# A change to a kernel

A Trainium2 kernel in Tile for eight cores. Each change is traced through the code before it is run; then its result is given, and at the end why.

## The inputs

From the reference program:

~~~python
D_MODEL = 1024
BATCH = 1
SEQ = 1024
DEPTH = 1
DN_HEAD_DIM = 128
DN_WIDTH = D_MODEL // 2
DN_HEADS = DN_WIDTH // DN_HEAD_DIM
SHORT_CONV = 4
GLA_VAL_DIM = 128
GLA_WIDTH = D_MODEL - DN_WIDTH
GLA_HEADS = GLA_WIDTH // GLA_VAL_DIM
GLA_KEY_DIM = GLA_VAL_DIM // 2
GLA_GATE_RANK = 16
GLA_TAU = 16.0
MIX_WIDTH = DN_WIDTH + GLA_WIDTH
IN_SPLITS = (DN_WIDTH, DN_WIDTH, DN_WIDTH, DN_WIDTH, DN_HEADS, DN_HEADS,
             GLA_HEADS * GLA_KEY_DIM, GLA_HEADS * GLA_KEY_DIM, GLA_WIDTH, GLA_WIDTH, GLA_GATE_RANK)
IN_WIDTH = sum(IN_SPLITS)
CHUNK = 64
D_FF = 2816
FFN_CONV = 3
ALPHA = (2.0 * DEPTH) ** 0.25
BETA_INIT = (8.0 * DEPTH) ** -0.25
EPS = 1e-6
kernel_name = "hybrid_deltanet_gla_convffn_deepnorm_adaln"
_first_inputs = setup_float32
_narrow_inputs = setup_float32
~~~

The reference program's inputs, by name, type and shape, before any split over the cores:

~~~text
x: bfloat16 [1, 1024, 1024]
c: bfloat16 [1, 1024]
ln0_g: bfloat16 [1024]
ln0_b: bfloat16 [1024]
w_ada: bfloat16 [1, 1024, 6144]
b_ada: bfloat16 [1, 6144]
w_in: bfloat16 [1, 1024, 3608]
dn_conv: bfloat16 [1, 4, 1536]
dn_a_log: bfloat16 [1, 4]
dn_dt_bias: bfloat16 [1, 4]
dn_norm_g: bfloat16 [1, 128]
gla_w_gate2: bfloat16 [1, 16, 256]
gla_b_gate: bfloat16 [1, 256]
gla_norm_g: bfloat16 [1, 128]
w_o: bfloat16 [1, 1024, 1024]
ln1_g: bfloat16 [1, 1024]
ln1_b: bfloat16 [1, 1024]
ffn_w_up: bfloat16 [1, 1024, 5632]
ffn_conv: bfloat16 [1, 3, 5632]
ffn_conv_b: bfloat16 [1, 5632]
ffn_w_down: bfloat16 [1, 2816, 1024]
ln2_g: bfloat16 [1, 1024]
ln2_b: bfloat16 [1, 1024]
~~~

## The kernel

This version passes the check below. Parts that the changes do not touch are left out, as marked.

~~~python
import numpy as np
import ml_dtypes
import concourse.bass as bass
from concourse import mybir
from concourse.libnrt import PhysicalAddress, get_dma_mask_from_physical, logical_to_physical_core_id
BF = mybir.dt.bfloat16
F32 = mybir.dt.float32
AF = mybir.ActivationFunctionType
ALU = mybir.AluOpType
AX = mybir.AxisListType
GROUPS = [list(range(8))]
ALPHA = 2.0 ** 0.25
EPS = 1e-6
NFF = 22
def input_shard_spec():
    r8 = ("core_a", "core_b", "hbm")
    hd = ("core_b", "hbm")
    return {
        "c": (None, r8),
        "w_ada": (None, r8, None),
        "dn_a_log": (None, hd),
        "gla_w_gate2": (None, None, hd),
        "gla_b_gate": (None, hd),
    }
LIMIT = 206 * 1024
LIFE = {
    "cf": (0, 1), "sumB": (4, 4), "xxx": (0, 0), "st": (0, 0), "mv": (0, 0), "hst": (0, 0), "lnv": (0, 0), "rs": (0, 0), "th": (0, 0), "sumA": (0, 0), "t8": (0, 0), "hTh": (0, 1), "rhs2": (0, 2), "brow": (0, 1), "yd": (0, 1), "spd": (0, 1), "junk2": (4, 4), "tb": (4, 5), "sso": (4, 4), "ft": (4, 4), "ftl": (4, 4), "st2": (7, 7), "y2": (7, 7),  "id0": (0, 9), "dum": (0, 0), "acs": (0, 0), "cb": (0, 7), "wupA": (0, 6), "wupB": (1, 6), "wdn": (5, 7), "wo": (4, 5),
    "r0T": (0, 5), "zg": (3, 4), "g2b": (0, 9), "b2b": (0, 9), "gtb": (0, 9),
    "wada": (0, 3), "xs": (0, 0), "xh": (0, 0), "xn": (0, 0), "xnh": (0, 0), "xr": (0, 4), "hT": (0, 4),
    "v1": (0, 0), "v2": (0, 0), "v3": (0, 4), "wqkv": (0, 1), "wgqk": (0, 3), "wzvg": (0, 4), "wgt": (0, 0),
    "ng": (0, 4), "diag": (0, 3), "gT": (0, 1), "ya": (0, 0), "sp": (0, 1), "laU": (0, 1), "dec": (0, 1),
    "dinc": (0, 4), "dstr": (0, 2), "E1": (0, 1), "E2": (0, 3), "E3": (0, 3), "E4": (0, 3), "pre": (0, 3),
    "KT": (1, 4), "QT": (1, 4), "K": (1, 3), "Q": (1, 4), "V": (1, 3), "vg": (0, 4), "sz": (0, 1),
    "qdm": (0, 4), "qd": (0, 4), "qg": (0, 4), "kdm": (0, 4), "gkT": (0, 3), "gkd": (0, 3), "gat": (0, 4),
    "Sx": (1, 4), "gS": (1, 3), "gSb": (1, 4), "sq": (1, 2), "sqT": (1, 2), "szv": (3, 4), "ez": (3, 3), "orow": (3, 4), "dfT": (3, 4), "gSin": (2, 4), "rxg": (2, 4), "kd": (1, 3), "vk": (1, 3), "deG": (1, 4),
    "N": (2, 2), "att": (2, 4), "SP": (3, 4), "rx": (3, 4), "Sin": (2, 4), "junk": (4, 4), "oz": (4, 4),
    "send": (4, 4), "recv": (2, 5), "oT": (4, 5), "dgt": (0, 0),
    "vv": (5, 5), "ony": (5, 5), "mean": (5, 5), "msq": (5, 5), "var": (5, 5), "rstd": (5, 5), "xc": (5, 5), "xt": (5, 6),
    "h1": (5, 6), "x1T": (5, 7), "act": (6, 7), "x1": (7, 7), "y2": (7, 7), "fin": (7, 8), "allo": (6, 8),
    "X4": (2, 3), "u": (3, 4), "nw": (3, 4), "AT": (3, 3), "QeT": (3, 4), "QPT": (3, 4),
}
def _consts():
    i = np.arange(128)
    r, c = i[:, None], i[None, :]
# ... lines 45 to 51 left out
    ident = np.eye(128, dtype=np.float32)
    def bd(k):
        return ((r // k) == (c // k)).astype(np.float32)
    masks = [ident, up, (r < c).astype(np.float32), bd(8)]
    for k in (8, 16, 32, 64):
        masks.append(-(bd(2 * k) - bd(k)) * up)
    b16 = np.concatenate(masks, axis=1).astype(ml_dtypes.bfloat16)
    fl = np.zeros((8, 128, 2), np.float32)
    for p in range(8):
        fl[p, :, 0] = 1.0 if p >= 4 else 0.0
        fl[p, :, 1] = 1.0 if p > 0 else 0.0
    return f32, b16, fl
def _route(arm, src, dst):
    base = arm.logical - arm.logical % 8
    a, b = (logical_to_physical_core_id(base + r, arm.pa.node_id) for r in (src, dst))
    p = PhysicalAddress.from_phys(b)
    return p.pnc, arm.pa.rid, get_dma_mask_from_physical(a, b)
def kernel(tc, ins, outs):
# ... lines 70 to 80 left out
    with tc.sbuf_pool(name="pers", bufs=1) as P, tc.psum_pool(name="ps", bufs=4) as PP:
        placed = []
        def ps(dt=F32, tag="mm"):
            return PP.tile([128, 2048 // (4 if dt == F32 else 2)], dt, name=tag, tag=tag)
        def pf(dt=F32):
            return ps(dt, "fl")
        def sb(name, shape, dt=BF, life=None):
            b, d = life or LIFE.get(name, (0, 9))
            n = 1
            for v_ in shape[1:]:
                n *= v_
            n = -(-n * (4 if dt == F32 else 2) // 64) * 64
            off = 0
            for o_, sz_, b_, d_ in sorted(placed):
                if b <= d_ and b_ <= d and off + n > o_ and o_ + sz_ > off:
                    off = o_ + sz_
            assert off + n <= LIMIT, (name, off, n, sorted(placed))
            placed.append((off, n, b, d))
            return P.tile(shape, dt, name=name, offset=off)
        cf = sb("cf", [128, 768], F32)
        cb = sb("cb", [128, 8, 128])
        ident = sb("id0", [128, 128])[:]
        flag = sb("flag", [128, 2], F32)
        U, LG, ONE = cf[:, 0:128], cf[:, 128:256], cf[:, 256:384]
        UMU = cf[:, 384:640]
        LG16 = cf[:, 640:768]
        m_inc, m_str, m_bd8 = cb[:, 1, :], cb[:, 2, :], cb[:, 3, :]
        halfm = sb("halfm", [128, 8], F32)
        halfp = sb("halfp", [128, 4], F32)
        epst = sb("epst", [128, 1], F32)
# ... lines 111 to 113 left out
        wo = sb("wo", [128, 8, 1024])
        r0T = sb("r0T", [128, 8, 160])
        zg = sb("zg", [128, 4, 2, 128])
# ... lines 117 to 120 left out
        modB = sb("modB", [128, 32], F32)
        def after(inst, others):
            inst = getattr(inst, "ins", inst)
            for o_ in others:
                tc.add_manual_dep(inst, getattr(o_, "ins", o_).name, mybir.DependencyInfo(mybir.DependencyClass.NoSync, mybir.DependencyReason.DATA), reason="table order")
        def table(name, others):
            after(nc.scalar.preload_act_table_set(name), others)
        exps, silus = [], []
# ... lines 129 to 134 left out
        v1 = sb("v1", [64, 128])
        v1b = sb("v1b", [108, 128], life=(0, 0))
        v2 = sb("v2", [88, 128])
        v3 = sb("v3", [44, 128])
# ... lines 139 to 145 left out
        alog = sb("alog", [128, 1])
        ng = sb("ng", [128, 2, 128])
        q1, q2 = nc.sync, nc.scalar
        def rows(name):
            return ins[name].rearrange("o (j p) -> (o j) p", p=128) if len(ins[name].shape) == 2 else ins[name].rearrange("(j p) -> j p", p=128)
        nc.gpsimd.memset(halfm[:], -0.5)
        nc.gpsimd.memset(halfp[:], 0.5)
        nc.gpsimd.memset(epst[:], EPS)
        onm = sb("onm", [128, 128])
        nc.gpsimd.memset(onm[:], 1.0)
        dum = sb("dum", [128, 512])
        nc.vector.memset(dum[:], 0.0)
        nc.gpsimd.dma_start(out=v1[0:48, :], in_=rows("b_ada"))
        nc.gpsimd.dma_start(out=v1[48:56, :], in_=rows("ln0_g"))
        nc.gpsimd.dma_start(out=v1[56:64, :], in_=rows("ln0_b"))
        nc.gpsimd.dma_start(out=v1b[0:8, :], in_=rows("ln1_g"))
        nc.gpsimd.dma_start(out=v1b[8:16, :], in_=rows("ln1_b"))
# ... lines 163 to 176 left out
        q2.dma_start(out=ident, in_=id_d[:, :])
        def warm(n, src=None):
            pt = pf()
            for _ in range(n):
                nc.tensor.matmul(pt[:], dum[:, 0:128], dum[:] if src is None else src, start=True, stop=True)
# ... lines 182 to 186 left out
        with tc.manual_schedule(engines={mybir.EngineType.PE, mybir.EngineType.DVE, mybir.EngineType.Activation}):
# ... lines 188 to 200 left out
            lnv = sb("lnv", [128, 4], F32)
            def act_stats(src, n, mean, ssq, sm):
                nc.scalar.activation(acs[0:n, :], src, AF.Identity, accum_out=sm)
                nc.scalar.activation(mean, sm, AF.Copy, scale=-1.0 / 1024)
                nc.scalar.activation(acs[0:n, :], src, AF.Square, bias=mean, accum_out=ssq)
# ... lines 206 to 209 left out
            def ada(j0, j1, name, gate, gate2=None):
# ... lines 211 to 219 left out
                with tc.collective(replica_groups=GROUPS, shared_outs=[every[:]], sems=1) as cc:
                    cc.remote_dma_broadcast_einops(every[:], mine[:], remote_sem=cc.sems[0], repeat="R p f -> S p R f")
                    if gate is not None:
                        nc.gpsimd.tensor_copy(gate, mine[:, 0:1])
                    cc.wait_inc(cc.sems[0], 16, acquire=[every[:]])
                return every
            for c in range(2):
# ... lines 227 to 270 left out
            def trn(c):
                for k in range(8):
                    nc.tensor.transpose(ptk[k // 2][:, (k % 2) * 512 + c * 128:(k % 2) * 512 + (c + 1) * 128], xn[:, c, k * 128:(k + 1) * 128], ident)
# ... lines 274 to 301 left out
            hTh = sb("hTh", [128, 8, 4])
            def bc8(ap, n):
                return ap.unsqueeze(2).to_broadcast((128, 8, n))
            for k in range(8):
# ... lines 306 to 309 left out
            xhT = sb("xhT", [128, 8, 5], F32)
# ... lines 311 to 313 left out
            nc.vector.tensor_tensor(hTh[:, :, 0:3], th[:], bc8(B1[:], 3), op=ALU.add)
        def f4(t):
            return t.rearrange("p c f -> p (c f)")
        def bc4(m, n=128):
            return m.unsqueeze(1).to_broadcast((m.shape[0], 4, n))
# ... lines 319 to 337 left out
        def proj(i):
            pt = pf()
            for k in range(8):
                nc.tensor.matmul(pt[:], wqkv[:, i, k, :], hT[:, k, :], start=k == 0, stop=k == 7)
            if i:
                nc.vector.tensor_copy(pre[:, i, 4:516], pt[:])
            else:
                nc.scalar.copy(pre[:, i, 4:516], pt[:])
        vg = sb("vg", [128, 4, 128])
        sz = sb("szv", [128, 4, 256])
        def gv(c):
            pt = pf()
            for k in range(8):
                nc.tensor.matmul(pt[:, 0:128], hT[:, k, c * 128:(c + 1) * 128], wzvg[:, k, 256:384], start=k == 0, stop=k == 7)
            nc.vector.tensor_copy(vg[:, c, :], pt[:, 0:128])
        def zg_(c):
            pt = pf()
            for k in range(8):
                nc.tensor.matmul(pt[:, 0:256], hT[:, k, c * 128:(c + 1) * 128], wzvg[:, k, 0:256], start=k == 0, stop=k == 7)
            silus.append(nc.scalar.activation(sz[:, c, :], pt[:, 0:256], AF.Silu))
        KT = sb("KT", [128, 512])
        QT = sb("QT", [128, 512])
        K = sb("K", [128, 4, 128])
        Q = sb("Q", [128, 4, 128])
        V = sb("V", [128, 4, 128])
        def convT(i, dT):
            pt = pf()
            for j in range(4):
                nc.tensor.matmul(pt[:], diag[:, 3 * j + i, :], pre[:, i, 1 + j:513 + j], start=j == 0, stop=j == 3)
            silus.append(nc.scalar.activation(dT[:], pt[:], AF.Silu))
        def convR(i, dR):
            pt = pf()
            for c in range(4):
                for j in range(4):
                    nc.tensor.matmul(pt[:, c * 128:(c + 1) * 128], pre[:, i, 1 + j + 128 * c:129 + j + 128 * c], diag[:, 3 * j + i, :], start=j == 0, stop=j == 3)
            silus.append(nc.scalar.activation(f4(dR[:]), pt[:], AF.Silu))
        def rowsT(src, dR, E):
            pt = pf(BF)
            for c in range(4):
                nc.tensor.transpose(pt[:, c * 128:(c + 1) * 128], src[:, c * 128:(c + 1) * 128], ident)
            E(f4(dR[:]), pt[:, 0:512])
# ... lines 379 to 385 left out
        with tc.manual_schedule(engines={mybir.EngineType.PE}):
# ... lines 387 to 471 left out
            N = sb("N", [128, 4, 128])
# ... lines 473 to 480 left out
        def nt(name):
            return sb(name, [128, 4, 128], life=LIFE.get(name, (2, 2)))
        ib = bc4(ident)
        ib2 = ident.unsqueeze(1).to_broadcast((128, 2, 128))
        T = {n: nt(n) for n in ("Nd", "NdT", "INdT", "N2", "A2", "N2T", "A4", "WT", "X0", "XT0", "Z0", "X1", "XT1", "X4")}
# ... lines 486 to 495 left out
        rqs = sb("rqs", [128, 4], F32)
        rk, rq = rn[:, 0, :], rn[:, 1, :]
# ... lines 498 to 502 left out
        nc.gpsimd.tensor_tensor(ri[:], ssn[:, 0, :], rk, op=ALU.mult)
        def mm(g, lhs, rhs, eye=False):
            pt = ps()
            for i in range(2):
                c = 2 * g + i
                o_ = pt[:, i * 128:(i + 1) * 128]
                if eye:
                    nc.tensor.matmul(o_, ident, ident, start=True, stop=False)
                nc.tensor.matmul(o_, lhs[:, c, :], rhs[:, c, :], start=not eye, stop=True)
            return pt[:, 0:256].rearrange("p (c f) -> p c f", f=128)
        def inv(g):
            sl = slice(2 * g, 2 * g + 2)
            A, D = nc.scalar.copy, nc.vector.tensor_copy
            E, F = (A, D) if g == 0 else (D, A)
# ... lines 517 to 552 left out
        qd = sb("qd", [64, 4, 128])
        qg = sb("qg", [64, 4, 128])
# ... lines 555 to 559 left out
        Sx = sb("Sx", [128, 256])
        nc.gpsimd.memset(Sx[:], 0.0)
        gS = sb("gS", [64, 4, 128], F32)
        gSb = sb("gSb", [64, 4, 128])
        def filler():
# ... lines 565 to 574 left out
            for cc_ in range(4):
                nc.tensor.transpose(pt[:, cc_ * 64:(cc_ + 1) * 64], gkT[:, cc_ * 128:(cc_ + 1) * 128], ident[0:64, 0:64])
            nc.vector.tensor_tensor(f4(gkd[:]), pt[:, 0:256], f4(E4[:]), op=ALU.mult)
            yield
        def run(gens):
            while gens:
                for g in list(gens):
                    try:
                        next(g)
                    except StopIteration:
                        gens.remove(g)
        run([inv(0), inv(1)])
        rowsT(KT, K, nc.scalar.copy)
        proj(2)
        convR(2, V)
# ... lines 590 to 592 left out
        for k in range(1, 4):
            q1.dma_start(out=wupA[:, k, :], in_=wup_d[:, k, :])
        nc.gpsimd.tensor_tensor(br[:], beta[:], rk, op=ALU.mult)
        nc.gpsimd.tensor_tensor(rkl[:], rk, eG[:, 4:8], op=ALU.mult)
        nc.gpsimd.tensor_scalar(nbr[:], br[:], -1.0, None, op0=ALU.mult)
        nc.gpsimd.tensor_scalar(rqs[:], rq, 128.0 ** -0.5, None, op0=ALU.mult)
        for c in range(4):
            nc.gpsimd.tensor_scalar(vk[:, c, 128:256], K[:, c, :], eG[:, c:c + 1], None, op0=ALU.mult)
            nc.gpsimd.tensor_scalar(vk[:, c, 0:128], V[:, c, :], ri[:, c:c + 1], None, op0=ALU.mult)
            nc.gpsimd.tensor_scalar(kd[:, c, :], K[:, c, :], rkl[:, c:c + 1], None, op0=ALU.mult)
        for k in range(4):
            q1.dma_start(out=wupB[:, k, :], in_=wup_d[:, 4 + k, :])
        X = T["X4"]
        u = nt("u")
        nw = nt("nw")
        AT = nt("AT")
        QeT = nt("QeT")
        pu = []
        for c in range(4):
            pt = ps()
            nc.tensor.matmul(pt[:, 0:256], X[:, c, :], vk[:, c, :], start=True, stop=True)
            nc.scalar.activation(nw[:, c, :], pt[:, 128:256], AF.Identity, scale=nbr[:, c:c + 1])
            nc.vector.tensor_scalar(u[:, c, :], pt[:, 0:128], br[:, c:c + 1], None, op0=ALU.mult)
            nc.gpsimd.tensor_scalar(deG[:, c, :], ident, eG[:, c:c + 1], None, op0=ALU.mult)
        for c in range(4):
            pt = ps()
            nc.tensor.matmul(pt[:, 0:128], nw[:, c, :], kd[:, c, :], start=True, stop=True)
            nc.vector.scalar_tensor_tensor(AT[:, c, :], ident, eG[:, 8 + c:9 + c], pt[:, 0:128], op0=ALU.mult, op1=ALU.add)
        SP = sb("SP", [128, 3, 256])
# ... lines 622 to 637 left out
        g0a, b0a = sb("g0a", [128, 8], F32), sb("b0a", [128, 8], F32)
# ... lines 639 to 642 left out
        for c in range(4):
            if c:
                nc.gpsimd.tensor_tensor(Pg[:, c:c + 1], Pg[:, c - 1:c], E3[:, c - 1, 127:128], op=ALU.mult)
            else:
                nc.gpsimd.memset(Pg[:, 0:1], 1.0)
        pgs = pf()
        for c in range(4):
            nc.tensor.matmul(pgs[0:64, c * 128:(c + 1) * 128], gkd[:, c, :], vg[:, c, :], start=True, stop=True)
        nc.scalar.copy(gS[:, 0, :], pgs[0:64, 0:128])
        nc.scalar.copy(gSb[:, 0, :], pgs[0:64, 0:128])
        for c in range(1, 4):
            nc.vector.scalar_tensor_tensor(gS[:, c, :] if c < 3 else Sx[0:64, 128:256], gS[:, c - 1, :], E3[:, c, 127:128], pgs[0:64, c * 128:(c + 1) * 128], op0=ALU.mult, op1=ALU.add)
            if c < 3:
                nc.scalar.copy(gSb[:, c, :], gS[:, c, :])
        Sin = sb("Sin", [128, 256])
        nc.gpsimd.memset(Sin[:], 0.0)
        with tc.collective(replica_groups=GROUPS, shared_outs=[Sin[:]], sems=1, alternate_barrier_sems=True) as cc:
            for arm in tc.SwitchCoreId([mybir.EngineType.Pool], n=512):
                me = arm.logical % 8
                if me < 4:
                    pnc, rid, mask = _route(arm, me, me + 4)
                    cc.remote_dma(Sin[:], Sx[:], remote_sem=cc.sems[0], pid=pnc, routing_id=rid, dma_engine_mask=mask)
                else:
                    cc.wait_entry_barrier(synchronizes=[Sin[:]])
                    cc.wait_inc(cc.sems[0], bin(_route(arm, me - 4, me)[2]).count("1"), acquire=[Sin[:]])
        nc.gpsimd.tensor_copy(wo[:, 0, 0:1], Sx[:, 255:256])
        q1.dma_start(out=wo[:], in_=ins["w_o"][0].rearrange("(k p) n -> p k n", p=128))
        pkq = pf()
        for c in range(4):
            cc_ = slice(c * 128, (c + 1) * 128)
            nc.tensor.matmul(pkq[:, cc_], KT[:, cc_], QT[:, cc_], start=True, stop=True)
        for c in range(4):
            nc.vector.scalar_tensor_tensor(att[:, c, :], pkq[:, c * 128:(c + 1) * 128], rk[:, c:c + 1], dinc[:, c, :], op0=ALU.mult, op1=ALU.mult)
        for c in range(4):
            pt = ps()
            nc.tensor.matmul(pt[:, 0:128], Q[:, c, :], deG[:, c, :], start=True, stop=False)
            nc.tensor.matmul(pt[:, 0:128], nw[:, c, :], att[:, c, :], start=False, stop=True)
            (nc.scalar.copy if c % 2 else nc.vector.tensor_copy)(QeT[:, c, :], pt[:, 0:128])
        QPT = nt("QPT")
        for c in range(1, 4):
            pt = ps()
            nc.tensor.matmul(pt[:, 0:128], SP[:, c - 1, 128:256], QeT[:, c, :], start=True, stop=True)
            nc.scalar.copy(QPT[:, c, :], pt[:, 0:128])
        for c in range(4):
            nc.scalar.activation(qg[:, c, :], qd[:, c, :], AF.Identity, scale=Pg[:, c:c + 1])
        for c in range(2):
            zg_(c)
            nc.gpsimd.tensor_tensor(zg[:, c].rearrange("p a f -> p (a f)"), sz[:, c, :], ng[:].rearrange("p a f -> p (a f)"), op=ALU.mult)
        pga = pf()
        p4 = pga[:].rearrange("p (c f) -> p c f", f=128)
        for c in range(4):
            nc.tensor.matmul(p4[0:64, c, :], kdm[:, c, 0:64], qdm[:, c, :], start=True, stop=True)
            nc.tensor.matmul(p4[64:128, c, 64:128], kdm[:, c, 64:128], qdm[:, c, 64:128], start=True, stop=True)
        nc.vector.tensor_tensor(gat[0:64], p4[0:64], m_inc[0:64].unsqueeze(1).to_broadcast((64, 4, 128)), op=ALU.mult)
        nc.vector.tensor_tensor(gat[64:128, :, 64:128], p4[64:128, :, 64:128], m_inc[64:128, 64:128].unsqueeze(1).to_broadcast((64, 4, 64)), op=ALU.mult)
        for c in range(2, 4):
            zg_(c)
            nc.gpsimd.tensor_tensor(zg[:, c].rearrange("p a f -> p (a f)"), sz[:, c, :], ng[:].rearrange("p a f -> p (a f)"), op=ALU.mult)
        table("natural_log_exp_and_others", silus)
        sumB = sb("sumB", [128, 32], F32)
        nc.vector.tensor_reduce(sumB[:], evB[:].rearrange("p r j -> p j r"), axis=AX.X, op=ALU.add)
        nc.vector.tensor_tensor(modB[:], sumB[:], b_adaT[:, 16:48], op=ALU.add)
        gt1, gtf1 = sb("gt1", [128, 8], F32), sb("gtf1", [128, 8], F32)
        S2, B2 = sb("S2", [128, 8], F32), sb("B2", [128, 8], F32)
        tb = sb("tb", [128, 8], F32)
        nc.vector.tensor_scalar(gt1[:], modB[:, 0:8], 1.0, None, op0=ALU.add)
        nc.vector.tensor_scalar(gtf1[:], modB[:, 24:32], 1.0, None, op0=ALU.add)
        sso = sb("sso", [128, 4, 2], F32)
        ft = sb("ft", [128, 4, 2], F32)
        ftl = sb("ftl", [128, 4, 2], F32)
        junk = sb("junk", [128, 2, 128], F32)
        bst = sb("bst", [128, 2, 6], F32, life=(4, 4))
        bmv = sb("bmv", [128, 2, 2], F32, life=(4, 4))
        oz = sb("oz", [128, 4, 256])
        dfT = sb("dfT", [128, 2, 4, 128])
        po = [pf() for _ in range(4)]
        for c in range(4):
            d, g = po[c][:, 0:128], po[c][:, 128:256]
            nc.tensor.matmul(d, att[:, c, :], u[:, c, :], start=True, stop=False)
            if c > 0:
                nc.tensor.matmul(d, QeT[:, c, :], SP[:, c - 1, 0:128], start=False, stop=False)
            nc.tensor.matmul(g, gat[:, c, :], vg[:, c, :], start=False, stop=False)
            if c > 0:
                nc.tensor.matmul(g, qd[:, c, :], gSb[:, c - 1, :], start=False, stop=False)
        for c in range(4):
            d, g = po[c][:, 0:128], po[c][:, 128:256]
            nc.tensor.matmul(d, (QPT if c else QeT)[:, c, :], Sin[:, 0:128], start=False, stop=False)
            nc.tensor.matmul(g, qg[:, c, :], Sin[0:64, 128:256], start=False, stop=True)
            nc.vector.tensor_tensor(oz[:, c, :], po[c][:, 0:256], zg[:, c].rearrange("p a f -> p (a f)"), op=ALU.mult)
            nc.scalar.activation(junk[:, 0, :], d, AF.Square, scale=rqs[:, c:c + 1], accum_out=sso[:, c, 0:1])
            if c % 2:
                nc.scalar.activation(junk[:, 1, :], g, AF.Square, accum_out=sso[:, c, 1:2])
            else:
                nc.vector.bn_stats(bst[:, c // 2, :], g)
                nc.vector.bn_aggr(bmv[:, c // 2, :], bst[:, c // 2, :])
        nc.vector.tensor_tensor(bmv[:, :, 0], bmv[:, :, 0], bmv[:, :, 0], op=ALU.mult)
        nc.vector.tensor_tensor(bmv[:, :, 0], bmv[:, :, 0], bmv[:, :, 1], op=ALU.add)
        nc.vector.tensor_scalar(sso[:, 0:4:2, 1], bmv[:, :, 0], 128.0, None, op0=ALU.mult)
        nc.scalar.activation(f4(ftl[:]), f4(sso[:]), AF.Ln, scale=1.0 / 128, bias=epst[:])
        nc.scalar.activation(f4(ft[:]), f4(ftl[:]), AF.Exp, scale=-0.5)
        nc.vector.tensor_tensor(ft[:, :, 0], ft[:, :, 0], rqs[:], op=ALU.mult)
        for c in range(4):
            nc.vector.tensor_scalar(dfT[:, 0, c, :], ident, ft[:, c, 0:1], None, op0=ALU.mult)
        for c in range(4):
            if c < 3:
                nc.scalar.activation(dfT[:, 1, c, :], ident, AF.Identity, scale=ft[:, c, 1:2])
            else:
                nc.vector.tensor_scalar(dfT[:, 1, c, :], ident, ft[:, c, 1:2], None, op0=ALU.mult)
        pt = ps()
        for _ in range(6):
            nc.tensor.matmul(pt[:], ident, oz[:, 1:3, :].rearrange("p c f -> p (c f)"), start=True, stop=True)
        send = sb("send", [128, 4, 2, 160])
        hal = sb("hal", [128, 2, 32], life=(4, 4))
        recv = sb("recv", [128, 2, 4, 160])
        nc.gpsimd.memset(recv[:, :, :, 128:160], 0.0)
        for j in range(2):
            pt = ps()
            for c in range(4):
                nc.tensor.matmul(pt[:, c * 128:(c + 1) * 128], oz[:, c, j * 128:(j + 1) * 128], dfT[:, j, c, :], start=True, stop=True)
            src = pt[:].rearrange("p (c f) -> p c f", f=128)
            E = nc.vector.tensor_copy if j else nc.scalar.copy
            E(send[:, :, j, 0:128], src)
            E(send[:, 1:4, j, 128:130], src[:, 0:3, 126:128])
            E(hal[:, j, 0:2], src[:, 3, 126:128])
        with tc.collective(replica_groups=GROUPS, shared_outs=[recv[:]], sems=2, alternate_barrier_sems=True) as cc:
            for arm in tc.SwitchCoreId([mybir.EngineType.Pool], n=512):
                me = arm.logical % 8
                b_, hh = me // 4 * 4, me % 4
                loc = 0
                for j in range(2):
                    todo = [(b_ + c, recv[:, j, hh, 0:130 if c else 128], send[:, c, j, 0:130 if c else 128]) for c in range(4)]
                    if b_ == 0:
                        todo.append((4, recv[:, j, hh, 128:130], hal[:, j, 0:2]))
                    for dst, o_, i_ in todo:
                        pnc, rid, mask = _route(arm, me, dst)
                        cc.remote_dma(o_, i_, remote_sem=cc.sems[0], pid=pnc, routing_id=rid, dma_engine_mask=mask, local_sem=cc.sems[1])
                        loc += bin(mask).count("1")
                src_ = [b_ + r for r in range(4)] + ([0, 1, 2, 3] if me == 4 else [])
                cc.wait_inc(cc.sems[0], 2 * sum(bin(_route(arm, r, me)[2]).count("1") for r in src_), acquire=[recv[:]])
                cc.wait_inc(cc.sems[1], loc, acquire_for_writing=[send[:], hal[:]], block_collective=True)
        nc.gpsimd.tensor_copy(wupA[:, 0, 0:1], recv[:, 0, 0, 0:1])
        wgate = nc.gpsimd.tensor_copy(wdn[:, 0, 0:1], recv[:, 0, 0, 0:1])
        q1.dma_start(out=wupA[:, 0, :], in_=wup_d[:, 0, :])
        for k in range(0, NFF, 2):
            q1.dma_start(out=wdn[:, k:k + 2, :], in_=wdn_d[:, k:k + 2, :])
        pr = [pf(BF), pf(BF)]
        for k in range(8):
            nc.tensor.transpose(pr[k % 2][:, k // 2 * 128:k // 2 * 128 + 128], xr[:, k * 128:(k + 1) * 128], ident)
        for k in range(8):
            if k % 2:
                nc.vector.tensor_scalar(r0T[:, k, 0:128], pr[k % 2][:, k // 2 * 128:k // 2 * 128 + 128], g0a[:, k:k + 1], b0a[:, k:k + 1], op0=ALU.mult, op1=ALU.add)
            else:
                nc.scalar.activation(r0T[:, k, 0:128], pr[k % 2][:, k // 2 * 128:k // 2 * 128 + 128], AF.Identity, scale=g0a[:, k:k + 1], bias=b0a[:, k:k + 1])
        tr = sb("tr", [128, 8, 2], F32)
        nc.vector.tensor_tensor(tr[:], xhT[:, :, 3:5], bc8(g0a[:], 2), op=ALU.mult)
        nc.vector.tensor_tensor(r0T[:, :, 128:130], tr[:], bc8(b0a[:], 2), op=ALU.add)
        pcv = ps(BF)
        nc.tensor.transpose(pcv[:, 0:44], v3[:], ident[0:44, 0:44])
        nc.vector.tensor_copy(cv3[:], pcv[:, 0:44])
        nc.vector.tensor_scalar(tb[:], modB[:, 16:24], 1.0, None, op0=ALU.add)
        nc.vector.tensor_tensor(S2[:], g1, tb[:], op=ALU.mult)
        nc.vector.tensor_tensor(tb[:], b1, tb[:], op=ALU.mult)
        nc.vector.tensor_tensor(B2[:], tb[:], modB[:, 8:16], op=ALU.add)
        S2h, B2h = sb("S2h", [128, 8], F32), sb("B2h", [128, 8], F32)
        nc.vector.tensor_scalar(S2h[:], S2[:], flag[:, 1:2], None, op0=ALU.mult)
        nc.vector.tensor_scalar(B2h[:], B2[:], flag[:, 1:2], None, op0=ALU.mult)
        g1a, b1a = sb("g1a", [128, 8], F32), sb("b1a", [128, 8], F32)
        nc.vector.tensor_scalar(g1a[:], g1, ALPHA, None, op0=ALU.mult)
        nc.vector.tensor_scalar(b1a[:], b1, ALPHA, None, op0=ALU.mult)
        pt = pf()
        for _ in range(5):
            nc.tensor.matmul(pt[:], ident, send[:, :, 1, 0:128], start=True, stop=True)
        gtb = sb("gtb", [128, 1024], life=(4, 7))
        dgt = sb("dgt", [128, 8, 128], life=(4, 6))
        for k in range(8):
            dg_ = nc.gpsimd.tensor_scalar(dgt[:, k, :], ident, gtf1[:, k:k + 1], None, op0=ALU.mult)
            after(dg_, [wgate])
        vv = sb("vv", [128, 8, 2, 160])
        ony = sb("ony", [128, 128])
        nc.gpsimd.memset(ony[:], 1.0 / 1024)
        for D in range(8):
            pt = ps()
            for k in range(8):
                nc.tensor.matmul(pt[:, 0:130], wo[:, k, D * 128:(D + 1) * 128], recv[:, k // 4, k % 4, 0:130], start=k == 0, stop=k == 7)
            nc.vector.scalar_tensor_tensor(vv[:, D, 0, 0:130], pt[:, 0:130], gt1[:, D:D + 1], r0T[:, D, 0:130], op0=ALU.mult, op1=ALU.add)
            nc.scalar.activation(vv[:, D, 1, 0:130], vv[:, D, 0, 0:130], AF.Square)
        pst = ps()
        for D in range(8):
            nc.tensor.matmul(pst[:, 0:260].rearrange("p (a f) -> p a f", f=130), ony[:], vv[:, D, :, 0:130], start=D == 0, stop=D == 7)
        for _ in range(2):
            pt = pf()
            for _ in range(5):
                nc.tensor.matmul(pt[:], ident, vv[:, 4:8, 1, 0:128], start=True, stop=True)
        m32 = sb("m32", [128, 130], F32, life=(5, 5))
        mean = sb("mean", [128, 130])
        msq = sb("msq", [128, 130], F32)
        var = sb("var", [128, 130], F32)
        rstd = sb("rstd", [128, 130])
        nc.vector.tensor_copy(m32[:], pst[:, 0:130])
        nc.scalar.copy(mean[:], m32[:])
        nc.vector.tensor_tensor(msq[:], m32[:], m32[:], op=ALU.mult)
        nc.vector.scalar_tensor_tensor(var[:], pst[:, 130:260], EPS, msq[:], op0=ALU.add, op1=ALU.subtract)
        nc.scalar.activation(msq[:], var[:], AF.Ln)
        nc.scalar.activation(rstd[:], msq[:], AF.Exp, scale=-0.5)
        xc = sb("xc", [128, 8, 160])
        xt = sb("xt", [128, 8, 160])
        h1 = sb("h1", [128, 8, 160])
        for lo, hi, E in ((0, 3, nc.vector), (6, 8, nc.gpsimd), (3, 6, nc.vector)):
            E.tensor_tensor(xc[:, lo:hi, 0:130], vv[:, lo:hi, 0, 0:130], mean[:].unsqueeze(1).to_broadcast((128, hi - lo, 130)), op=ALU.subtract)
        for lo, hi, E in ((0, 2, nc.vector), (6, 8, nc.gpsimd), (2, 6, nc.vector)):
            E.tensor_tensor(xt[:, lo:hi, 0:130], xc[:, lo:hi, 0:130], rstd[:].unsqueeze(1).to_broadcast((128, hi - lo, 130)), op=ALU.mult)
        thh = sb("thh", [128, 8, 2], F32, life=(5, 5))
        hacts = []
        for k in range(8):
            if k in (1, 4, 6, 7):
                hacts.append(nc.scalar.activation(h1[:, k, 2:130], xt[:, k, 0:128], AF.Identity, scale=S2[:, k:k + 1], bias=B2[:, k:k + 1]))
            else:
                nc.vector.tensor_scalar(h1[:, k, 2:130], xt[:, k, 0:128], S2[:, k:k + 1], B2[:, k:k + 1], op0=ALU.mult, op1=ALU.add)
            if k == 3:
                nc.vector.tensor_tensor(thh[:], xt[:, :, 128:130], S2h[:].unsqueeze(2).to_broadcast((128, 8, 2)), op=ALU.mult)
                nc.vector.tensor_tensor(h1[:, :, 0:2], thh[:], B2h[:].unsqueeze(2).to_broadcast((128, 8, 2)), op=ALU.add)
        table("silu_and_others", hacts)
        x1T = sb("x1T", [128, 8, 128])
        for k in range(8):
            nc.gpsimd.tensor_scalar(x1T[:, k, :], xt[:, k, 0:128], g1a[:, k:k + 1], b1a[:, k:k + 1], op0=ALU.mult, op1=ALU.add)
        ring = {}
        def wk(nm):
            if nm not in ring:
                ring[nm] = [[sb("%s%d" % (nm, i_), [128, 128], life=(6, 6)) for i_ in range(4)], 0]
            lst = ring[nm]
            lst[1] += 1
            return lst[0][lst[1] % 4]
        act = sb("act", [128, NFF, 128])
        allo = sb("allo", [128, 8, 1024])
        fsil = []
        def conv(o_, j, dst):
            t0 = wk("t0")
            t1 = wk("t1")
            nc.scalar.activation(t0[:], o_[:, 2:130], AF.Identity, scale=cv3[:, j:j + 1], bias=fcb[:, j:j + 1])
            nc.vector.scalar_tensor_tensor(t1[:], o_[:, 1:129], cv2[:, 44 + j:45 + j], t0[:], op0=ALU.mult, op1=ALU.add)
            nc.vector.scalar_tensor_tensor(dst, o_[:, 0:128], cv2[:, j:j + 1], t1[:], op0=ALU.mult, op1=ALU.add)
        for i in range(NFF):
            pts = []
            for a, j in enumerate((i, NFF + i)):
                pt = pf() if a else ps()
                pts.append(pt)
                for k in range(8):
                    nc.tensor.matmul(pt[:, 0:130], (wupA if k < 4 else wupB)[:, k % 4, j * 128:(j + 1) * 128], h1[:, k, 0:130], start=k == 0, stop=k == 7)
# ... lines 891 to 905 left out
        pt = ps(BF)
# ... lines 907 to 946 left out
        with tc.collective(replica_groups=GROUPS, shared_outs=[allo[:]], sems=3) as cc:
            for arm in tc.SwitchCoreId([mybir.EngineType.Pool], n=512):
# ... lines 949 to 952 left out
                if me == 0:
                    n = sum(bin(_route(arm, r, 0)[2]).count("1") for r in range(8))
                    for i, (a, b) in enumerate(cuts):
                        cc.wait_inc(cc.sems[i], n, acquire=[allo[:, :, a:b]])
        o3 = outs[0][0].rearrange("(r p) f -> p r f", p=128)
        for i, (a, b) in enumerate(cuts):
            (nc.sync if i % 2 else nc.scalar).dma_start(out=o3[:, :, a:b], in_=allo[:, :, a:b])
~~~

## The check

Each version is built for the chip and then run in the instruction-level simulator with its race detector on. The run must end, and the outputs must be finite and agree with the reference within bounds. A version can fail by a data race, a semaphore race, a deadlock, NaN or inf, wrong values, a read of memory that it has not written, or a refusal by the build. The simulator fills memory that was never written with NaN and refuses most reads of bytes that still belong to an earlier tile. Tile gives a tile its slot at its first write; tiles of one tag take their slots in the order in which the code first writes them, while other ready work may be reordered; a deadlock over slots is found when the kernel is built.

## Change 1, to the kernel above

~~~diff
--- before.py
+++ after.py
@@ -35,7 +35,7 @@
     "Sx": (1, 4), "gS": (1, 3), "gSb": (1, 4), "sq": (1, 2), "sqT": (1, 2), "szv": (3, 4), "ez": (3, 3), "orow": (3, 4), "dfT": (3, 4), "gSin": (2, 4), "rxg": (2, 4), "kd": (1, 3), "vk": (1, 3), "deG": (1, 4),
     "N": (2, 2), "att": (2, 4), "SP": (3, 4), "rx": (3, 4), "Sin": (2, 4), "junk": (4, 4), "oz": (4, 4),
     "send": (4, 4), "recv": (2, 5), "oT": (4, 5), "dgt": (0, 0),
-    "vv": (5, 5), "ony": (5, 5), "mean": (5, 5), "msq": (5, 5), "var": (5, 5), "rstd": (5, 5), "xc": (5, 5), "xt": (5, 6),
+    "vv": (5, 5), "mean": (5, 5), "msq": (5, 5), "var": (5, 5), "rstd": (5, 5), "xc": (5, 5), "xt": (5, 6),
     "h1": (5, 6), "x1T": (5, 7), "act": (6, 7), "x1": (7, 7), "y2": (7, 7), "fin": (7, 8), "allo": (6, 8),
     "X4": (2, 3), "u": (3, 4), "nw": (3, 4), "AT": (3, 3), "QeT": (3, 4), "QPT": (3, 4),
 }
@@ -153,6 +153,8 @@
         nc.gpsimd.memset(epst[:], EPS)
         onm = sb("onm", [128, 128])
         nc.gpsimd.memset(onm[:], 1.0)
+        ony = sb("ony", [128, 128])
+        nc.gpsimd.memset(ony[:], 1.0 / 1024)
         dum = sb("dum", [128, 512])
         nc.vector.memset(dum[:], 0.0)
         nc.gpsimd.dma_start(out=v1[0:48, :], in_=rows("b_ada"))
@@ -596,6 +598,8 @@
         nc.gpsimd.tensor_tensor(rkl[:], rk, eG[:, 4:8], op=ALU.mult)
         nc.gpsimd.tensor_scalar(nbr[:], br[:], -1.0, None, op0=ALU.mult)
         nc.gpsimd.tensor_scalar(rqs[:], rq, 128.0 ** -0.5, None, op0=ALU.mult)
+        rqn = sb("rqn", [128, 4], F32)
+        nc.gpsimd.tensor_scalar(rqn[:], rq, 1.0 / 128, None, op0=ALU.mult)
         for c in range(4):
             nc.gpsimd.tensor_scalar(vk[:, c, 128:256], K[:, c, :], eG[:, c:c + 1], None, op0=ALU.mult)
             nc.gpsimd.tensor_scalar(vk[:, c, 0:128], V[:, c, :], ri[:, c:c + 1], None, op0=ALU.mult)
@@ -665,7 +669,7 @@
                 else:
                     cc.wait_entry_barrier(synchronizes=[Sin[:]])
                     cc.wait_inc(cc.sems[0], bin(_route(arm, me - 4, me)[2]).count("1"), acquire=[Sin[:]])
-        nc.gpsimd.tensor_copy(wo[:, 0, 0:1], Sx[:, 255:256])
+        wogate = nc.gpsimd.tensor_copy(wo[:, 0, 0:1], Sx[:, 255:256])
         q1.dma_start(out=wo[:], in_=ins["w_o"][0].rearrange("(k p) n -> p k n", p=128))
         pkq = pf()
         for c in range(4):
@@ -687,7 +691,9 @@
             nc.scalar.activation(qg[:, c, :], qd[:, c, :], AF.Identity, scale=Pg[:, c:c + 1])
         for c in range(2):
             zg_(c)
-            nc.gpsimd.tensor_tensor(zg[:, c].rearrange("p a f -> p (a f)"), sz[:, c, :], ng[:].rearrange("p a f -> p (a f)"), op=ALU.mult)
+            zp = nc.gpsimd.tensor_tensor(zg[:, c].rearrange("p a f -> p (a f)"), sz[:, c, :], ng[:].rearrange("p a f -> p (a f)"), op=ALU.mult)
+            if c:
+                after(zp, [wogate])
         pga = pf()
         p4 = pga[:].rearrange("p (c f) -> p c f", f=128)
         for c in range(4):
@@ -697,8 +703,9 @@
         nc.vector.tensor_tensor(gat[64:128, :, 64:128], p4[64:128, :, 64:128], m_inc[64:128, 64:128].unsqueeze(1).to_broadcast((64, 4, 64)), op=ALU.mult)
         for c in range(2, 4):
             zg_(c)
-            nc.gpsimd.tensor_tensor(zg[:, c].rearrange("p a f -> p (a f)"), sz[:, c, :], ng[:].rearrange("p a f -> p (a f)"), op=ALU.mult)
-        table("natural_log_exp_and_others", silus)
+            zp = nc.gpsimd.tensor_tensor(zg[:, c].rearrange("p a f -> p (a f)"), sz[:, c, :], ng[:].rearrange("p a f -> p (a f)"), op=ALU.mult)
+            if c:
+                after(zp, [wogate])
         sumB = sb("sumB", [128, 32], F32)
         nc.vector.tensor_reduce(sumB[:], evB[:].rearrange("p r j -> p j r"), axis=AX.X, op=ALU.add)
         nc.vector.tensor_tensor(modB[:], sumB[:], b_adaT[:, 16:48], op=ALU.add)
@@ -716,70 +723,71 @@
         oz = sb("oz", [128, 4, 256])
         dfT = sb("dfT", [128, 2, 4, 128])
         po = [pf() for _ in range(4)]
+        recv = sb("recv", [128, 2, 4, 160])
+        nc.gpsimd.memset(recv[:, :, :, 0:2], 0.0)
         for c in range(4):
             d, g = po[c][:, 0:128], po[c][:, 128:256]
             nc.tensor.matmul(d, att[:, c, :], u[:, c, :], start=True, stop=False)
             if c > 0:
                 nc.tensor.matmul(d, QeT[:, c, :], SP[:, c - 1, 0:128], start=False, stop=False)
             nc.tensor.matmul(g, gat[:, c, :], vg[:, c, :], start=False, stop=False)
-            if c > 0:
-                nc.tensor.matmul(g, qd[:, c, :], gSb[:, c - 1, :], start=False, stop=False)
+        for c in range(1, 4):
+            nc.tensor.matmul(po[c][:, 128:256], qd[:, c, :], gSb[:, c - 1, :], start=False, stop=False)
+        for c in range(4):
+            nc.tensor.matmul(po[c][:, 128:256], qg[:, c, :], Sin[0:64, 128:256], start=False, stop=False)
+        sqs = []
         for c in range(4):
             d, g = po[c][:, 0:128], po[c][:, 128:256]
-            nc.tensor.matmul(d, (QPT if c else QeT)[:, c, :], Sin[:, 0:128], start=False, stop=False)
-            nc.tensor.matmul(g, qg[:, c, :], Sin[0:64, 128:256], start=False, stop=True)
+            nc.tensor.matmul(d, (QPT if c else QeT)[:, c, :], Sin[:, 0:128], start=False, stop=True)
             nc.vector.tensor_tensor(oz[:, c, :], po[c][:, 0:256], zg[:, c].rearrange("p a f -> p (a f)"), op=ALU.mult)
-            nc.scalar.activation(junk[:, 0, :], d, AF.Square, scale=rqs[:, c:c + 1], accum_out=sso[:, c, 0:1])
+            sqs.append(nc.scalar.activation(junk[:, 0, :], d, AF.Square, scale=rqn[:, c:c + 1], accum_out=sso[:, c, 0:1]))
             if c % 2:
-                nc.scalar.activation(junk[:, 1, :], g, AF.Square, accum_out=sso[:, c, 1:2])
+                sqs.append(nc.scalar.activation(junk[:, 1, :], g, AF.Square, scale=128.0 ** -0.5, accum_out=sso[:, c, 1:2]))
             else:
                 nc.vector.bn_stats(bst[:, c // 2, :], g)
                 nc.vector.bn_aggr(bmv[:, c // 2, :], bst[:, c // 2, :])
-        nc.vector.tensor_tensor(bmv[:, :, 0], bmv[:, :, 0], bmv[:, :, 0], op=ALU.mult)
-        nc.vector.tensor_tensor(bmv[:, :, 0], bmv[:, :, 0], bmv[:, :, 1], op=ALU.add)
-        nc.vector.tensor_scalar(sso[:, 0:4:2, 1], bmv[:, :, 0], 128.0, None, op0=ALU.mult)
-        nc.scalar.activation(f4(ftl[:]), f4(sso[:]), AF.Ln, scale=1.0 / 128, bias=epst[:])
-        nc.scalar.activation(f4(ft[:]), f4(ftl[:]), AF.Exp, scale=-0.5)
-        nc.vector.tensor_tensor(ft[:, :, 0], ft[:, :, 0], rqs[:], op=ALU.mult)
-        for c in range(4):
-            nc.vector.tensor_scalar(dfT[:, 0, c, :], ident, ft[:, c, 0:1], None, op0=ALU.mult)
-        for c in range(4):
-            if c < 3:
-                nc.scalar.activation(dfT[:, 1, c, :], ident, AF.Identity, scale=ft[:, c, 1:2])
+                nc.vector.scalar_tensor_tensor(sso[:, c, 1:2], bmv[:, c // 2, 0:1], bmv[:, c // 2, 0:1], bmv[:, c // 2, 1:2], op0=ALU.mult, op1=ALU.add)
+        nc.gpsimd.tensor_scalar(f4(ftl[:]), f4(sso[:]), EPS, None, op0=ALU.add)
+        nc.gpsimd.tensor_tensor(f4(ft[:]), f4(ftl[:]), halfm[:, 0:8], op=ALU.pow)
+        nc.gpsimd.tensor_tensor(ft[:, :, 0], ft[:, :, 0], rqs[:], op=ALU.mult)
+        dacts = []
+        for j, c, E in ((0, 0, 0), (1, 0, 1), (0, 1, 0), (1, 1, 0), (1, 2, 1), (0, 2, 0), (1, 3, 1), (0, 3, 0)):
+            if E:
+                dacts.append(nc.scalar.activation(dfT[:, j, c, :], ident, AF.Identity, scale=ft[:, c, j:j + 1]))
             else:
-                nc.vector.tensor_scalar(dfT[:, 1, c, :], ident, ft[:, c, 1:2], None, op0=ALU.mult)
+                nc.vector.tensor_scalar(dfT[:, j, c, :], ident, ft[:, c, j:j + 1], None, op0=ALU.mult)
         pt = ps()
-        for _ in range(6):
-            nc.tensor.matmul(pt[:], ident, oz[:, 1:3, :].rearrange("p c f -> p (c f)"), start=True, stop=True)
-        send = sb("send", [128, 4, 2, 160])
-        hal = sb("hal", [128, 2, 32], life=(4, 4))
-        recv = sb("recv", [128, 2, 4, 160])
-        nc.gpsimd.memset(recv[:, :, :, 128:160], 0.0)
-        for j in range(2):
-            pt = ps()
-            for c in range(4):
-                nc.tensor.matmul(pt[:, c * 128:(c + 1) * 128], oz[:, c, j * 128:(j + 1) * 128], dfT[:, j, c, :], start=True, stop=True)
-            src = pt[:].rearrange("p (c f) -> p c f", f=128)
-            E = nc.vector.tensor_copy if j else nc.scalar.copy
-            E(send[:, :, j, 0:128], src)
-            E(send[:, 1:4, j, 128:130], src[:, 0:3, 126:128])
-            E(hal[:, j, 0:2], src[:, 3, 126:128])
+        for n_ in range(12):
+            nc.tensor.matmul(pt[:], ident, oz[:, 1:3, :].rearrange("p c f -> p (c f)") if n_ < 6 else oz[:, 2:4, :].rearrange("p c f -> p (c f)"), start=True, stop=True)
+        send = sb("send", [128, 2, 544])
+        sevs = {0: [], 1: []}
+        for g in range(2):
+            for j in range(2):
+                pt = ps()
+                for i in range(2):
+                    c = 2 * g + i
+                    nc.tensor.matmul(pt[:, i * 128:(i + 1) * 128], oz[:, c, j * 128:(j + 1) * 128], dfT[:, j, c, :], start=True, stop=True)
+                E = nc.vector.tensor_copy if j else nc.scalar.copy
+                sevs[j].append(E(send[:, j, 2 + 256 * g:258 + 256 * g], pt[:, 0:256]))
+        table("natural_log_exp_and_others", silus + sqs + dacts + sevs[0])
         with tc.collective(replica_groups=GROUPS, shared_outs=[recv[:]], sems=2, alternate_barrier_sems=True) as cc:
             for arm in tc.SwitchCoreId([mybir.EngineType.Pool], n=512):
                 me = arm.logical % 8
                 b_, hh = me // 4 * 4, me % 4
                 loc = 0
+                todo = []
                 for j in range(2):
-                    todo = [(b_ + c, recv[:, j, hh, 0:130 if c else 128], send[:, c, j, 0:130 if c else 128]) for c in range(4)]
+                    todo += [(c, b_ + c, recv[:, j, hh, 0 if c else 2:130], send[:, j, c * 128 + (0 if c else 2):c * 128 + 130]) for c in range(4)]
                     if b_ == 0:
-                        todo.append((4, recv[:, j, hh, 128:130], hal[:, j, 0:2]))
-                    for dst, o_, i_ in todo:
+                        todo.append((4, 4, recv[:, j, hh, 0:2], send[:, j, 512:514]))
+                if True:
+                    for _, dst, o_, i_ in sorted(todo, key=lambda t_: t_[0] // 2):
                         pnc, rid, mask = _route(arm, me, dst)
                         cc.remote_dma(o_, i_, remote_sem=cc.sems[0], pid=pnc, routing_id=rid, dma_engine_mask=mask, local_sem=cc.sems[1])
                         loc += bin(mask).count("1")
                 src_ = [b_ + r for r in range(4)] + ([0, 1, 2, 3] if me == 4 else [])
                 cc.wait_inc(cc.sems[0], 2 * sum(bin(_route(arm, r, me)[2]).count("1") for r in src_), acquire=[recv[:]])
-                cc.wait_inc(cc.sems[1], loc, acquire_for_writing=[send[:], hal[:]], block_collective=True)
+                cc.wait_inc(cc.sems[1], loc, acquire_for_writing=[send[:]], block_collective=True)
         nc.gpsimd.tensor_copy(wupA[:, 0, 0:1], recv[:, 0, 0, 0:1])
         wgate = nc.gpsimd.tensor_copy(wdn[:, 0, 0:1], recv[:, 0, 0, 0:1])
         q1.dma_start(out=wupA[:, 0, :], in_=wup_d[:, 0, :])
@@ -790,16 +798,18 @@
             nc.tensor.transpose(pr[k % 2][:, k // 2 * 128:k // 2 * 128 + 128], xr[:, k * 128:(k + 1) * 128], ident)
         for k in range(8):
             if k % 2:
-                nc.vector.tensor_scalar(r0T[:, k, 0:128], pr[k % 2][:, k // 2 * 128:k // 2 * 128 + 128], g0a[:, k:k + 1], b0a[:, k:k + 1], op0=ALU.mult, op1=ALU.add)
+                r_ = nc.vector.tensor_scalar(r0T[:, k, 2:130], pr[k % 2][:, k // 2 * 128:k // 2 * 128 + 128], g0a[:, k:k + 1], b0a[:, k:k + 1], op0=ALU.mult, op1=ALU.add)
             else:
-                nc.scalar.activation(r0T[:, k, 0:128], pr[k % 2][:, k // 2 * 128:k // 2 * 128 + 128], AF.Identity, scale=g0a[:, k:k + 1], bias=b0a[:, k:k + 1])
+                r_ = nc.scalar.activation(r0T[:, k, 2:130], pr[k % 2][:, k // 2 * 128:k // 2 * 128 + 128], AF.Identity, scale=g0a[:, k:k + 1], bias=b0a[:, k:k + 1])
+            after(r_, sevs[k % 2])
         tr = sb("tr", [128, 8, 2], F32)
-        nc.vector.tensor_tensor(tr[:], xhT[:, :, 3:5], bc8(g0a[:], 2), op=ALU.mult)
-        nc.vector.tensor_tensor(r0T[:, :, 128:130], tr[:], bc8(b0a[:], 2), op=ALU.add)
+        r_ = nc.vector.tensor_tensor(tr[:], xhT[:, :, 3:5], bc8(g0a[:], 2), op=ALU.mult)
+        after(r_, sevs[1])
+        nc.vector.tensor_tensor(r0T[:, :, 0:2], tr[:], bc8(b0a[:], 2), op=ALU.add)
         pcv = ps(BF)
         nc.tensor.transpose(pcv[:, 0:44], v3[:], ident[0:44, 0:44])
         nc.vector.tensor_copy(cv3[:], pcv[:, 0:44])
-        nc.vector.tensor_scalar(tb[:], modB[:, 16:24], 1.0, None, op0=ALU.add)
+        after(nc.vector.tensor_scalar(tb[:], modB[:, 16:24], 1.0, None, op0=ALU.add), sevs[1])
         nc.vector.tensor_tensor(S2[:], g1, tb[:], op=ALU.mult)
         nc.vector.tensor_tensor(tb[:], b1, tb[:], op=ALU.mult)
         nc.vector.tensor_tensor(B2[:], tb[:], modB[:, 8:16], op=ALU.add)
@@ -810,16 +820,14 @@
         nc.vector.tensor_scalar(g1a[:], g1, ALPHA, None, op0=ALU.mult)
         nc.vector.tensor_scalar(b1a[:], b1, ALPHA, None, op0=ALU.mult)
         pt = pf()
-        for _ in range(5):
-            nc.tensor.matmul(pt[:], ident, send[:, :, 1, 0:128], start=True, stop=True)
+        for n_ in range(9):
+            nc.tensor.matmul(pt[:], ident, (oz[:, 1:3, :].rearrange("p c f -> p (c f)") if n_ < 2 else send[:, 1, 0:512]), start=True, stop=True)
         gtb = sb("gtb", [128, 1024], life=(4, 7))
         dgt = sb("dgt", [128, 8, 128], life=(4, 6))
         for k in range(8):
             dg_ = nc.gpsimd.tensor_scalar(dgt[:, k, :], ident, gtf1[:, k:k + 1], None, op0=ALU.mult)
             after(dg_, [wgate])
         vv = sb("vv", [128, 8, 2, 160])
-        ony = sb("ony", [128, 128])
-        nc.gpsimd.memset(ony[:], 1.0 / 1024)
         for D in range(8):
             pt = ps()
             for k in range(8):
@@ -833,15 +841,13 @@
             pt = pf()
             for _ in range(5):
                 nc.tensor.matmul(pt[:], ident, vv[:, 4:8, 1, 0:128], start=True, stop=True)
-        m32 = sb("m32", [128, 130], F32, life=(5, 5))
         mean = sb("mean", [128, 130])
         msq = sb("msq", [128, 130], F32)
         var = sb("var", [128, 130], F32)
         rstd = sb("rstd", [128, 130])
-        nc.vector.tensor_copy(m32[:], pst[:, 0:130])
-        nc.scalar.copy(mean[:], m32[:])
-        nc.vector.tensor_tensor(msq[:], m32[:], m32[:], op=ALU.mult)
+        nc.scalar.activation(msq[:], pst[:, 0:130], AF.Square)
         nc.vector.scalar_tensor_tensor(var[:], pst[:, 130:260], EPS, msq[:], op0=ALU.add, op1=ALU.subtract)
+        nc.vector.tensor_copy(mean[:], pst[:, 0:130])
         nc.scalar.activation(msq[:], var[:], AF.Ln)
         nc.scalar.activation(rstd[:], msq[:], AF.Exp, scale=-0.5)
         xc = sb("xc", [128, 8, 160])
@@ -853,18 +859,19 @@
             E.tensor_tensor(xt[:, lo:hi, 0:130], xc[:, lo:hi, 0:130], rstd[:].unsqueeze(1).to_broadcast((128, hi - lo, 130)), op=ALU.mult)
         thh = sb("thh", [128, 8, 2], F32, life=(5, 5))
         hacts = []
+        nc.vector.tensor_tensor(thh[:], xt[:, :, 0:2], S2h[:].unsqueeze(2).to_broadcast((128, 8, 2)), op=ALU.mult)
+        hal_ = nc.vector.tensor_tensor(h1[:, :, 0:2], thh[:], B2h[:].unsqueeze(2).to_broadcast((128, 8, 2)), op=ALU.add)
         for k in range(8):
             if k in (1, 4, 6, 7):
-                hacts.append(nc.scalar.activation(h1[:, k, 2:130], xt[:, k, 0:128], AF.Identity, scale=S2[:, k:k + 1], bias=B2[:, k:k + 1]))
+                hacts.append(nc.scalar.activation(h1[:, k, 2:130], xt[:, k, 2:130], AF.Identity, scale=S2[:, k:k + 1], bias=B2[:, k:k + 1]))
             else:
-                nc.vector.tensor_scalar(h1[:, k, 2:130], xt[:, k, 0:128], S2[:, k:k + 1], B2[:, k:k + 1], op0=ALU.mult, op1=ALU.add)
-            if k == 3:
-                nc.vector.tensor_tensor(thh[:], xt[:, :, 128:130], S2h[:].unsqueeze(2).to_broadcast((128, 8, 2)), op=ALU.mult)
-                nc.vector.tensor_tensor(h1[:, :, 0:2], thh[:], B2h[:].unsqueeze(2).to_broadcast((128, 8, 2)), op=ALU.add)
+                hv_ = nc.vector.tensor_scalar(h1[:, k, 2:130], xt[:, k, 2:130], S2[:, k:k + 1], B2[:, k:k + 1], op0=ALU.mult, op1=ALU.add)
+                if k > 2:
+                    after(hv_, [hal_])
         table("silu_and_others", hacts)
         x1T = sb("x1T", [128, 8, 128])
         for k in range(8):
-            nc.gpsimd.tensor_scalar(x1T[:, k, :], xt[:, k, 0:128], g1a[:, k:k + 1], b1a[:, k:k + 1], op0=ALU.mult, op1=ALU.add)
+            nc.gpsimd.tensor_scalar(x1T[:, k, :], xt[:, k, 2:130], g1a[:, k:k + 1], b1a[:, k:k + 1], op0=ALU.mult, op1=ALU.add)
         ring = {}
         def wk(nm):
             if nm not in ring:
~~~

### Trace

1. The diff, in order.
- LIFE drops `"ony": (5, 5)`, and `ony` is allocated and set near `onm`, with default life (0, 9). SBUF, 256 bytes per partition.
- New `rqn` [128, 4] F32, a Pool product of `rq`.
- `wogate` names the Pool copy into `wo[:, 0, 0:1]`. `zp` products for c ≥ 1 are placed after it.
- The `table("natural_log_exp_and_others", ...)` call moves after the send copies.
- `recv` is allocated earlier, and its memset covers columns 0:2 instead of 128:160.
- The `po` matmuls (tag "fl", four banks) are reordered, with new stop flags.
- The statistics change scaling, and Ln/Exp become a Pool `pow`. `dfT` writes are reordered.
- `send` becomes [128, 2, 544], `hal` goes, and copies run by pairs of chunks.
- The remote DMA slices, order and local wait change.
- `r0T`, `xt`, `h1` and `x1T` place the halo in columns 0:2. Order edges on `sevs` are added.
- The filler matmuls before `gtb` read `oz` and `send[:, 1, 0:512]`.
- `m32` goes, and `msq` and `mean` read `pst` directly. The `h1` halo pair moves forward.

2. `ony`: `nc.gpsimd.memset(ony[:], 1.0 / 1024)` comes long before the matmul `ony[:], vv[:, D, :, 0:130]`. The same name is written and read. Growth is 256 bytes of longer life, plus 64 for `rqn`, while `hal` and `m32` go; the total cannot be formed, because allocations are left out.

3. Do the new Pool order edges make a cycle? `wogate` reads `Sx`, written by the DVE chain and others before the collective. `zp` reads `sz` and `ng`. `wogate` needs nothing from `zg`, and it precedes `zp` in the code. In the second loop c is 2 and 3, so `if c:` is always true. The edges agree with program order, so no cycle arises.

4. `po` groups. For c = 0: d starts with `start=True`, then g is written with `start=False`. For c = 2: d start, d `QeT`, g `gat`; later g `gSb[:, 1, :]`, g `qg`, then d `QPT`. The Trainium skill's PSUM page states that `first_mm` clears the bits of the whole bank, and that a matmul without it overwrites where bits are clear. Each of the four tiles has its own bank, so one start per bank, issued first, serves both column ranges. The g columns get overwrite, then add. The final d carries `stop=True` and `last_mm` has no observable effect on hardware. The readers `oz`, Square and `bn_stats` come after both final matmuls for that c. This closes.

5. Statistics. Formerly `Square(rqs*d)` summed, times 1/128: rq²·d²/128/128. Now `rqn = rq/128`, so squares give rq²·d²/16384, the same number. For odd c, scale 128^-0.5 gives the mean square of g. For even c, `bmv0*bmv0 + bmv1` is mean² plus variance, again the mean square. Rows: c = 0 and 2 write `sso[:, c, 1:2]` on DVE, c = 1 and 3 on ScalarE, and `sso[:, c, 0:1]` on ScalarE for all c. All 8 values are written before `f4(sso[:])`. Then `pow` with `halfm[:, 0:8]`, which is -0.5 and shape [128, 8], replaces exp(-0.5·ln). All operands are SBUF, so GpSimd may touch them. `ft[:, :, 0]` is multiplied by `rqs`, as before.

6. `dfT`: the list gives (0,0),(1,0),(0,1),(1,1),(1,2),(0,2),(1,3),(0,3), all eight pairs once. The table switch follows `silus + sqs + dacts + sevs[0]`, all ScalarE instructions that precede it in the code. The next Ln is on `var`, later. No backward edge.

7. `send` writes. `send[:, j, 2 + 256 * g:258 + 256 * g]`: g = 0 writes 2:258, g = 1 writes 258:514, for j = 0 and 1. Chunk c therefore occupies 2+128c to 130+128c. Written in total: columns 2:514. Columns 0:2 and 514:544 have no writer; the printed span from the allocation onward holds no memset of `send`.

8. Remote reads of `send`. c = 0: `send[:, j, 2:130]`. c = 1: 128:258, whose first two columns are tokens 126 and 127, the halo. c = 3: 384:514. The halo to core 4: 512:514, tokens 510 and 511. All lie inside 2:514. Receiving: c = 0 fills `recv` 2:130 and the others 0:130. Columns 0:2 on core 0 stay zero from the memset, and on core 4 come from cores 0 to 3.

9. Counts. Each sender makes two DMAs (j = 0, 1) to each destination of its batch, and cores 0 to 3 two more to core 4. Core 4 waits for 2·(its four plus cores 0..3), and every other core for 2·four. The DMA order by `t_[0] // 2` leaves the sums unchanged. `loc` adds every mask, and `hal` is no longer needed in the wait because no DMA reads it. Column overlap on core 4: own-batch sources write 2:130 and the halo writes 0:2, disjoint.

10. Does the earlier `recv` memset race with arrivals? It is a local Pool write ahead of the collective that names `shared_outs=[recv[:]]`, as the old one was. Nothing printed reads or writes `recv` between.

11. Filler before `send`: 12 matmuls read `oz[:, 1:3]` and `oz[:, 2:4]`, 512 columns each, all written by `oz[:, c, :]` for c = 0..3. These are clean.

12. Filler after: `for n_ in range(9)`, with `(oz[:, 1:3, :]... if n_ < 2 else send[:, 1, 0:512])`. Trips 0 and 1 read `oz`. Trips 2 to 8 read `send[:, 1, 0:512]`, that is columns 0 to 511 at j = 1. Are columns 0 and 1 ever written? By step 7 the lowest column written at j = 1 is 2. The old filler read `send[:, :, 1, 0:128]`, which the old copies wrote entirely. The layout moved data two columns to the right, but this read still begins at 0. Four bytes per partition, on all 128 partitions, are read without a writer.

13. What stands in those bytes? `send` has life (4, 4), so its place is one that tiles of other phases may hold. Either an earlier tile's data remain there, or NaN from memory never written. Both cases are reads that the check refuses. The product goes to `pt`, which nobody reads, so no output value depends on it; the read itself happens on every schedule.

14. The remaining places. `r0T` writes 2:130 and 0:2, and `vv` reads 0:130: complete. `xt[:, :, 0:2]` feeds the halo of `h1`, `xt[:, k, 2:130]` the body, and `x1T` the same body: consistent. `msq` is squared from `pst` 0:130 on ScalarE, `var` reads `msq` and 130:260 on DVE, and `mean` copies 0:130. Tile orders these accesses, and DVE takes one PSUM input each time. `hal_` precedes h1 k = 3 and 5 on DVE and depends on `xt` and `S2h`, B2h only: no cycle.

15. Weighing: the arithmetic, counts and halo layout hold together. The one fault found is `send[:, 1, 0:512]` reading columns 0:2, certain on every core and every schedule. The forecast is a refused read of unwritten or foreign bytes. The remaining doubt is that the values end in a discarded PSUM tile, in which case NaN on the way or no notice at all is conceivable.

Verdict before the run: it reads memory that it has not written, or goes out of bounds (chance of passing: 9 in 100).

### Result

The version read memory that it had not written, or went out of bounds.

~~~text
concourse.bass_interp.WorkerFailure: Worker process crashed during simulation: 3 (exit code 1), 4 (exit code 1), 6 (exit code 1), 7 (exit code 1), 8 (exit code 1)
Worker 3 raised RuntimeError: Attempt to read data for sbuf tensor send_1993 (id: 165) accessed memory that's potentially conflicting with
- wada_127 (line 99, id: 25)
(The other workers' errors are in this exception's `raised`, and on stderr.)
~~~

## Trying a fix

Steps 12 and 13 found this fault. `send_1993` is the tile read by `send[:, 1, 0:512]`, whose columns 0:2 have no writer. `wada_127`, life (0, 3), is the earlier owner of those bytes; id 165 and id 25 name the two tiles, and line 99 is the `P.tile` call in the helper `sb`. The printed error is worker 3's.

~~~diff
--- before.py
+++ after.py
@@ -822,5 +822,5 @@
         pt = pf()
         for n_ in range(9):
-            nc.tensor.matmul(pt[:], ident, (oz[:, 1:3, :].rearrange("p c f -> p (c f)") if n_ < 2 else send[:, 1, 0:512]), start=True, stop=True)
+            nc.tensor.matmul(pt[:], ident, (oz[:, 1:3, :].rearrange("p c f -> p (c f)") if n_ < 2 else send[:, 1, 2:514]), start=True, stop=True)
         gtb = sb("gtb", [128, 1024], life=(4, 7))
         dgt = sb("dgt", [128, 8, 128], life=(4, 6))
~~~

The read 2:514 still has 512 columns and is exactly what the two copies at j = 1 write, 2:258 and 258:514, so no foreign byte remains in it. No space, count or output changes. The remote reads lie inside the same span. What remains is a second fault hidden behind the crash, such as a race on `recv` after its earlier memset or an ordering trouble; nothing printed shows one. Chance of passing: 88 in 100.

The patched version passed the check.

The run confirms that the refused read was the filler's: with `send[:, 1, 2:514]` as the only change, the check passes. The patch cures the fault and does not only quiet the check, since all 512 columns now read are written by the two copies at j = 1. It adds no order and gives up no part of the change, and the hidden second fault that the forecast allowed for did not appear. The patched version was not run on a chip.

## Why change 1 failed

The deciding rule comes from the check: it refuses most reads of bytes that still belong to an earlier tile, this matmul's among them, even where the product is thrown away. Before the change the filler read `send[:, :, 1, 0:128]`, a range that the old copies filled from column 0, so nothing unwritten was in it.

On a chip the matmul would stream stale bytes into `pt`, which no printed line reads, and each use has `start=True`, which overwrites; by the printed lines only the checker objects (not run).

The trace in hindsight. The forecast of the trace was right, and step 12 decided it. Step 13 left open "an earlier tile's data remain there, or NaN"; for worker 3 the message settles it as an earlier tile. The doubt in step 15, "NaN on the way or no notice at all", is settled too.

One detail of step 1 is false: it lists `x1T` among the tiles that place the halo in columns 0:2, but `x1T` is [128, 8, 128] and holds no halo, as step 14 has it; `h1` had its halo in 0:2 before the change too. Nothing in the forecast rested on this.

Step 2 formed no space total because allocations are left out; the run got past the build, so space was no obstacle. The pass of the patched version supports steps 4, 8, 9 and 14 in the simulator only.

To carry over. When a buffer's layout is shifted to make room for a halo, recompute the column range of every reader against the union of the writes, including warm-up matmuls whose result is thrown away.
